# A change to a kernel

A Trainium2 kernel in raw Bass. Each change is traced through the code before it is run; then its result is given, and at the end why.

## The inputs

From the reference program:

~~~python
D_MODEL = 1024
BATCH = 1
SEQ = 256
DEPTH = 2
GRID_W = 64
CTX_LEN = 256
EPS = 1e-6
N_HEADS = 8
HEAD_DIM = 64
V_DIM = 2 * HEAD_DIM
QK_W = N_HEADS * 2 * HEAD_DIM
ATTN_W = N_HEADS * V_DIM
ROPE_HALF = HEAD_DIM // 2
ROPE_BASE = 10000.0
Q_BLOCK = 128
POOL_SIZES = (2, 4, 8, 16)
N_POOL_GROUPS = 4
POOL_W = D_MODEL
POOL_G = POOL_W // N_POOL_GROUPS
CONV_W = D_MODEL
CONV_K = 3
N_BRANCH = 3
N_MOD = 6
N_KEYS = 128
N_EXPERTS = N_KEYS * N_KEYS
PEER_HEADS = 8
PEER_TOPK = 16
PEER_QDIM = 256
PEER_HALF = PEER_QDIM // 2
PEER_CHUNK = 128
Q_OFF = 0
K_OFF = Q_OFF + QK_W
V_OFF = K_OFF + QK_W
POOL_OFF = V_OFF + ATTN_W
CIN_OFF = POOL_OFF + POOL_W
CB_OFF = CIN_OFF + CONV_W
CC_OFF = CB_OFF + CONV_W
GATE_OFF = CC_OFF + CONV_W
IN_W = GATE_OFF + N_BRANCH * D_MODEL
PLE_DIM = 256
MIX_WIDTH = D_MODEL
RET_HEAD_DIM = 128
RET_HEADS = (MIX_WIDTH // 2) // RET_HEAD_DIM
RET_WIDTH = RET_HEADS * RET_HEAD_DIM
MOBA_HEAD_DIM = 128
MOBA_WIDTH = MOBA_HEADS * MOBA_HEAD_DIM
def setup_inputs(seed=0):
    out = dict(first_inputs(seed))
    for name, value in second_inputs(seed + 1).items():
        if name != "x":
            out[name + "_2"] = value
    return out
def setup_inputs(seed=0):
    import zlib
    import numpy as np
    out = dict(_drawn_inputs(seed))
    spreads = {}
    factors = {'q_norm_g': 5.734,
     'k_norm_g': 5.631,
     'lam_vecs': 2.861,
     'attn_norm_g': 4.069,
     'pool_scale': 3.441,
     'norm_g_2': 2.954,
     'ret_norm_g_2': 6.261,
     'q_norm_g_2': 8.0,
     'k_norm_g_2': 8.0,
     'ple_norm_g_2': 15.82}
    for name, (base, spread) in spreads.items():
        noise = np.random.default_rng([zlib.crc32(name.encode()), seed]).standard_normal(out[name].shape)
        drawn = base * np.exp(spread * noise) if base else spread * noise
        out[name] = __import__('jax').numpy.asarray(drawn.astype(out[name].dtype))
    for name, factor in factors.items():
        out[name] = (out[name] * factor).astype(out[name].dtype)
    return out
~~~

## The kernel

This version passes the check below. Parts that the changes do not touch are left out, as marked.

~~~python
import math
from contextlib import ExitStack
import numpy as np
import concourse.bass as bass
from concourse import mybir
F32 = mybir.dt.float32
U32 = mybir.dt.uint32
ALU = mybir.AluOpType
ACT = mybir.ActivationFunctionType
AX_X = mybir.AxisListType.X
P = 128
BANK = 512
D = 1024
KC = D // P
SEQ = 256
NT = 2
N_HEADS, HEAD_DIM = 8, 64
GRID_W = 64
EPS = 1e-6
# ... lines 20 to 32 left out
class Counts:
# ... lines 34 to 38 left out
    def at(self, key):
# ... lines 40 to 43 left out
    def inc(self, ins, *key):
        self.n += self.step
        ins.then_inc(self.sem, self.step)
        if key:
            self.counts.put(key, self.n)
        return self.n
class Lane:
# ... lines 51 to 56 left out
    def inc(self, ins, *key):
        self.last = self.ops.inc(ins, *key)
    def until(self, signal, value):
        if self.passed.get(signal, 0) < value:
            self.e.wait_ge(signal.sem, value)
            self.passed[signal] = value
    def wait_ge(self, of, *key):
        signal = of.ops if isinstance(of, Lane) else of
        self.until(signal, signal.counts.at(key))
# ... lines 66 to 70 left out
    def mark(self, *key):
        self.ops.counts.put(key, max(self.ops.n, 1))
# ... lines 73 to 75 left out
def together(main, sides):
# ... lines 77 to 85 left out
    while due is not None:
        due = next(side, None)
class Kernel:
    def __init__(self, nc, ctx, counts, dram):
        self.nc, self.d, self.counts = nc, dram, counts
        def signal(name, step):
            return Signal(ctx.enter_context(nc.semaphore(name)), counts, step)
        self.pe = Lane("pe", nc.tensor, signal("pe_ops", 1))
        self.act = Lane("act", nc.scalar, signal("act_ops", 1))
        self.dve = Lane("dve", nc.vector, signal("dve_ops", 1))
# ... lines 96 to 104 stand in the diff
        self.lam_in = signal("lam_landed", 16)
        self.taps_in = signal("taps_landed", 16)
        self.band_in = signal("band_landed", 16)
        self.keys_in = signal("keys_landed", 16)
        self.first_q_in = signal("first_query_weights_landed", 16)
        self.ahead_in = signal("ahead_landed", 16)
        self.tables_in = signal("tables_landed", 16)
        self.p_in = signal("p_landed", 16)
        self.stored = signal("stored", 16)
        self.mods_out = [signal(f"mods_stored{g}", 16) for g in range(3)]
# ... lines 115 to 121 stand in the diff
            return ctx.enter_context(nc.sbuf_tensor(name, [P, *shape], dt))
        self.h = sb("h", 4, D)
        self.xT = sb("xT", KC, BANK)
        self.w = [sb(f"w{s}", KC * BANK) for s in range(2)]
        self.big = sb("big", 4, 4 * D)
        self.merged = sb("merged", 4, D)
# ... lines 128 to 133 stand in the diff
        self.small = sb("small", 640)
        self.tmp2 = sb("tmp2", 4, BANK)
        self.mrow = sb("mrow", BANK)
        self.smallu = sb("smallu", 96, dt=U32)
        self.ps = ctx.enter_context(nc.psum_tensor("ps", [P, 8, BANK], F32))
# ... lines 139 to 141 left out
        self.mcol = self.small[:, 320:384]
    def side_lanes(self):
        return [e.beside() for e in (self.pe, self.act, self.dve, self.pool, self.sp)]
    def ba(self, tile):
        return self.big[:, tile, 3 * D:4 * D]
    def end(self, lane, stage):
        lane.mark("end", stage, lane.name)
    def after(self, lane, stage):
        for e in self.engines:
            lane.wait_ge(e, "end", stage, e.name)
    def load_w(self, sp, s, parts, release, *key):
        if self.w_release[s]:
            sp.wait_ge(self.pe, *self.w_release[s])
        for dst, src in parts[:-1]:
            self.w_in[s].inc(sp.e.dma_start(dst, src))
        self.w_in[s].inc(sp.e.dma_start(*parts[-1]), "w", *key)
        self.w_release[s] = release
    def wk(self, s, kc=KC):
        return self.w[s][:, 0:kc * BANK].rearrange("p (k n) -> p k n", k=kc)
    def load_row(self, sp, i, row, *key, dst=None):
        n = row.shape[-1]
        dst = self.bc[:, i, 0:n] if dst is None else dst
        self.row_in[i].inc(sp.e.dma_start(dst, row.broadcast_to((P, n))), "row", *key)
    def linear_load(self, sp, name, c, source, kc=KC, last=0):
        self.load_w(sp, c % 2, [(self.wk(c % 2, kc), source(c))], (name, "mm", c, last), name, c)
    def linear_sp(self, sp, name, chunks, source, kc=KC, last=0):
        for c in range(chunks):
            self.linear_load(sp, name, c, source, kc, last)
    def linear_pe(self, pe, name, lhs, tiles, chunks, out, kc=KC, rows=P, flip=0, guard=None, beside=None):
        nb = len(tiles)
        for c in range(chunks):
            s = c % 2
            pe.wait_ge(self.w_in[s], "w", name, c)
            for i, tile in enumerate(tiles):
                b = (c + flip) % 2 * nb + i
                if c > 1:
                    pe.wait_ge(out, name, "out", c - 2, i)
                if guard:
                    guard(c, i)
                for k in range(kc):
                    ins = pe.e.matmul(self.ps[0:rows, b, :], lhs(k, tile), self.wk(s, kc)[:, k, :], start=k == 0, stop=k == kc - 1)
                pe.inc(ins, name, "mm", c, i)
            if beside:
                beside(c)
    def transposed_pe(self, pe, name, src, n_tiles, banks=8, ready=None):
# ... lines 187 to 197 left out
    def transposed_act(self, act, name, n_tiles, dst, banks=8):
# ... lines 199 to 208 left out
    def norm_act(self, act, name, tiles):
        junk = self.tmp[:, 0:2, :].rearrange("p a b -> p (a b)")
        for i, tile in enumerate(tiles):
            act.inc(act.x.activation(junk, self.h[:, tile, :], ACT.Square, accum_out=self.small[:, 8 + i:9 + i]))
        act.mark(name, "squares")
    def norm_pool(self, pool, name, n, col=8):
        s = self.small[:, col:col + n]
        pool.wait_ge(self.dve, name, "mean")
        pool.inc(pool.e.tensor_tensor(s, s, self.minus_half.broadcast_to((P, n)), ALU.pow), name, "rstd")
    def norm_dve(self, dve, name, tiles, dst, slots, modulated):
        n = len(tiles)
        gain = None
        if slots is not None:
            gain, shift = self.bc[:, slots[0], :], self.bc[:, slots[2], :]
# ... lines 223 to 228 left out
        dve.wait_ge(self.act, name, "squares")
        dve.inc(dve.x.tensor_scalar(s, s, 1.0 / D, EPS, ALU.mult, ALU.add), name, "mean")
        dve.wait_ge(self.pool, name, "rstd")
        for i, tile in enumerate(tiles):
            rstd = self.small[:, 8 + i:9 + i]
# ... lines 234 to 242 left out
    def expert_rows_sp(self, sp, l, name):
        rows = (self.d["norm2_g"][l:l + 1, :], self.mod_row(l, 0, 3)(1), self.mod_row(l, 0, 3)(0))
        for n, (row, dst) in enumerate(zip(rows, self.expert_rows())):
            self.load_row(sp, 3 + n, row, name, n, dst=dst)
    def expert_gain_dve(self, dve, name):
        gain, scale, _ = self.expert_rows()
        for i in range(3):
            dve.wait_ge(self.row_in[3 + i], "row", name, i)
        dve.inc(dve.x.scalar_tensor_tensor(out=gain, in0=scale, scalar=1.0, in1=gain, op0=ALU.add, op1=ALU.mult))
    def expert_norm_act(self, act, l, tile):
        act.wait_ge(self.dve, f"mix{l}", "added", tile)
        act.inc(act.x.activation(self.merged[:, tile, :], self.h[:, tile, :], ACT.Square, accum_out=self.small[:, 8 + tile:9 + tile]), f"norm2{l}0", "squares", tile)
    def expert_norm_pool(self, pool, name, tile):
        s = self.small[:, 8 + tile:9 + tile]
        pool.wait_ge(self.dve, name, "mean", tile)
        pool.inc(pool.e.tensor_tensor(s, s, self.minus_half, ALU.pow), name, "rstd", tile)
    def expert_norm_dve(self, dve, name, tile):
        s, out = self.small[:, 8 + tile:9 + tile], self.merged[:, tile, :]
        gain, _, shift = self.expert_rows()
        dve.wait_ge(self.act, name, "squares", tile)
        dve.inc(dve.x.tensor_scalar(s, s, 1.0 / D, EPS, ALU.mult, ALU.add), name, "mean", tile)
        dve.wait_ge(self.pool, name, "rstd", tile)
        dve.inc(dve.x.scalar_tensor_tensor(out=out, in0=self.h[:, tile, :], scalar=s, in1=gain, op0=ALU.mult, op1=ALU.mult))
        dve.inc(dve.x.tensor_tensor(out, out, shift, ALU.add), name, "normed", tile)
        if tile:
            dve.mark(name, "normed")
    def start_sp(self, sp):
        d = self.d
# ... lines 271 to 282 stand in the diff
        dve.inc(dve.e.memset(self.minus_half, -0.5))
        dve.inc(dve.e.memset(self.root_2_pi, ROOT))
        dve.inc(dve.e.memset(self.ps[:, 6:8, 0:P], 0.0))
        dve.wait_ge(self.pool, "iota")
# ... lines 287 to 289 left out
    def mods_start_sp(self, sp):
        self.c_in.inc(sp.e.dma_start(self.small[:, 32:48].rearrange("p (k s) -> p k s", s=2), self.d["c_cols"]), "c")
        self.bmod_in.inc(sp.e.dma_start(self.ident[:, :], self.d["ident"]))
        self.bmod_in.inc(sp.e.dma_start(self.small[:, 416:432], self.d["norm1_cols"]))
        self.bmod_in.inc(sp.e.dma_start(self.mrow[0:96, 0:P], self.d["b_mod"].rearrange("l (c n) -> (l c) n", n=P)), "b_mod")
    def mod_load(self, sp, n, slot):
        self.mod_slot[n] = slot
        self.load_w(sp, slot, [(self.wk(slot), self.columns("w_mod", n // 12, n % 12))], ("mod", n), "mod", n)
# ... lines 298 to 301 left out
    def mod_pe(self, pe, n):
        cT, slot, bank = self.small[:, 32:48], self.mod_slot[n], 6 + n % 2
        w = self.wk(slot)
        pe.wait_ge(self.w_in[slot], "w", "mod", n)
        if n >= 2:
            pe.wait_ge(self.act, "mod column" if (n - 2) % 12 < 4 else "mod copied", n - 2)
        for k in range(KC):
            for g in range(4):
                pe.e.matmul(self.ps[32 * g:32 * g + 2, bank, 0:P], cT[:, 2 * k:2 * k + 2], w[:, k, g * P:(g + 1) * P], start=k == 0, stop=False)
        for g in range(4):
            m = 4 * n + g
            ins = pe.e.matmul(self.ps[32 * g:32 * g + 2, bank, 0:P], self.ident[0:96, m:m + 1].broadcast_to((96, 2)), self.mrow[0:96, 0:P],
                              start=False, stop=True)
        pe.inc(ins, "mod", n)
        if 0 < n % 12 < 4:
            self.mod_turn_pe(pe, n - 1)
    def mod_turn_pe(self, pe, n):
        picked = self.ident[0:98, :].rearrange("p (g s) -> p g s", g=4)[:, :, 0:2]
        pe.wait_ge(self.act, "mod copied", n)
        ins = pe.e.matmul(self.ps[:, 6 + n % 2, P:P + 8], self.mrow[0:98, self.mod_place(n)], picked, start=True, stop=True)
        pe.inc(ins, "mod turned", n)
    def mod_out_act(self, act, n):
        l, c, at = n // 12, n % 12, self.mod_place(n)
        act.wait_ge(self.pe, "mod", n)
        if n >= 3:
            if (n - 3) % 12 < 4:
                act.wait_ge(self.pe, "mod turned", n - 3)
            else:
                act.wait_ge(self.mods_out[n % 3], "mods", n - 3)
        act.inc(act.e.copy(self.mrow[0:98, at], self.ps[0:98, 6 + n % 2, 0:P]), "mod copied", n)
        if 0 < c < 4:
            self.mod_column_act(act, n - 1)
        elif c >= 4:
            act.wait_ge(act, "mod copied", n)
            for g in range(4):
                stored = act.e.dma_start(self.d["mods"][l][:, c * BANK + g * P:c * BANK + (g + 1) * P], self.mrow[32 * g:32 * g + 2, at])
                self.mods_out[n % 3].inc(stored, *(("mods", n) if g == 3 else ()))
    def mod_column_act(self, act, n):
        first = 32 * (n // 12) + 8 * (n % 12)
        act.wait_ge(self.pe, "mod turned", n)
        act.inc(act.e.copy(self.mcol[:, first:first + 8], self.ps[:, 6 + n % 2, P:P + 8]), "mod column", n)
    def mod_columns_dve(self, dve, l):
        scale = self.mcol[:, 32 * l + 16:32 * l + 32].rearrange("p (k s) -> p k s", s=2)
        gain = self.small[:, 416 + 8 * l:424 + 8 * l].unsqueeze(2).broadcast_to((P, KC, 2))
        dve.wait_ge(self.bmod_in, "b_mod")
        dve.wait_ge(self.act, "mod column", 12 * l + 3)
        dve.inc(dve.x.scalar_tensor_tensor(out=scale, in0=scale, scalar=1.0, in1=gain, op0=ALU.add, op1=ALU.mult), "mod gain", l)
    def rstd_dve(self, dve, name, tiles, dst):
        n = len(tiles)
        s = self.small[:, 8:8 + n]
        dve.wait_ge(self.act, name, "squares")
        dve.inc(dve.x.tensor_scalar(s, s, 1.0 / D, EPS, ALU.mult, ALU.add), name, "mean")
        dve.wait_ge(self.pool, name, "rstd")
        for i, tile in enumerate(tiles):
            dve.inc(dve.x.tensor_scalar(dst(i), self.h[:, tile, :], self.small[:, 8 + i:9 + i], None, ALU.mult), name, "scaled", i)
    def modulated_pe(self, pe, name, src, n):
        for k in range(KC):
            for t in range(n):
                if not k:
                    pe.wait_ge(self.dve, name, "scaled", t)
                ins = pe.e.transpose(self.ps[:, k, t * P:(t + 1) * P], src(t)[:, k * P:(k + 1) * P], self.ident[:, :])
            pe.inc(ins, name, "turn", k)
    def modulated(self, lane, name, l, streams, dst):
        for k in range(lane is self.dve, KC, 2):
            lane.wait_ge(self.pe, name, "turn", k)
            lane.wait_ge(self.dve, "mod gain", l)
            for i, s in enumerate(streams):
                at = 32 * l + 2 * k + s
                shift, gain = self.mcol[:, at:at + 1], self.mcol[:, at + 16:at + 17]
                out, src = dst[:, k, i * SEQ:(i + 1) * SEQ], self.ps[:, k, i * SEQ:(i + 1) * SEQ]
                if lane is self.act:
                    lane.inc(lane.e.activation(out, src, ACT.Identity, scale=gain, bias=shift))
# ... lines 374 to 379 stand in the diff
    def mod_act(self, act):
        act.wait_ge(self.c_in, "c")
        act.inc(act.e.activation(self.small[:, 64:80], self.small[:, 32:48], ACT.Tanh, scale=0.5), "c tanh")
    def mod_dve(self, dve):
# ... lines 384 to 391 left out
    def norm_rope_dve(self, dve, l, tile, scratch):
# ... lines 393 to 396 left out
        dve.wait_ge(self.gain_in, "qk gain", l)
        dve.inc(dve.x.tensor_tensor(sq, qk, qk, ALU.mult))
        dve.inc(dve.x.reduce_sum(ss, sq, AX_X))
        dve.inc(dve.x.tensor_scalar(ss, ss, 1.0 / 64, EPS, ALU.mult, ALU.add), "rope", l, tile, "mean")
        dve.wait_ge(self.pool, "rope", l, tile, "rstd")
# ... lines 402 to 405 left out
    def k_norm_dve(self, dve, l, tile, scratch):
# ... lines 407 to 411 left out
        dve.inc(dve.x.tensor_scalar(ss, ss, 1.0 / 64, EPS, ALU.mult, ALU.add), "rope", l, tile, "mean")
        dve.wait_ge(self.pool, "rope", l, tile, "rstd")
# ... lines 414 to 420 left out
    def norm_rope_pool(self, pool, l, tile):
        n = 32 if tile < 2 else 16
        ss = self.small[:, 256:256 + n]
        pool.wait_ge(self.dve, "rope", l, tile, "mean")
        pool.inc(pool.e.tensor_tensor(ss, ss, self.minus_half.broadcast_to((P, n)), ALU.pow), "rope", l, tile, "rstd")
# ... lines 426 to 436 left out
    def lhs(self, k, tile):
        return self.xT[:, k, tile * P:(tile + 1) * P]
# ... lines 439 to 444 left out
    def project_act(self, act, name, tiles, first, chunks, flip=0, beside=None):
        nb = len(tiles)
        for c in range(chunks):
            for i, tile in enumerate(tiles):
                at = (first(tile) + c) * BANK
                act.wait_ge(self.pe, name, "mm", c, i)
                act.inc(act.e.copy(self.big[:, tile, at:at + BANK], self.ps[:, (c + flip) % 2 * nb + i, :]), name, "out", c, i)
            if beside:
                beside(c)
# ... lines 454 to 463 left out
    def conv_pe(self, pe, l, n, beside):
        for c in range(KC):
            s = c % 2
            view = self.w[s][:, 0:3 * D].rearrange("p (k g n) -> p k g n", k=KC, g=3)
            pe.wait_ge(self.w_in[s], "w", "conv", l, c)
# ... lines 469 to 475 left out
    def conv_act(self, act, l, n, beside):
        for c in range(KC):
            s = c % 2
            act.wait_ge(self.pe, "conv", l, "mm", c, 2)
# ... lines 480 to 483 left out
    def conv_dve(self, dve, l, streams):
# ... lines 485 to 490 left out
        for c in range(KC):
# ... lines 492 to 496 left out
            dve.wait_ge(self.pe, "conv", l, "mm", c, 1)
# ... lines 498 to 505 left out
    def gated_sp(self, sp, l, branch, product, beside=None):
# ... lines 507 to 524 left out
    def gated_pe(self, pe, l, branch, tiles, product, beside=None):
        name, n = ("gated", l, branch), len(tiles)
        for c in range(2):
            s = 0 if product == "conv" else c
            pe.wait_ge(self.w_in[s], "w", name, "gate", c)
# ... lines 530 to 538 left out
            for i, tile in enumerate(tiles):
# ... lines 540 to 543 left out
                if product == "conv":
                    pe.wait_ge(self.w_in[1], "w", name, "product", c)
# ... lines 546 to 549 left out
                else:
                    pe.wait_ge(self.w_in[2], "w", name, "product", 0)
# ... lines 552 to 560 left out
    def gated_act(self, act, l, branch, tiles, product, beside=None):
# ... lines 562 to 572 left out
    def gated_dve(self, dve, l, branch, tiles, product, first, scale_row=None, beside=None):
        name, n = ("gated", l, branch), len(tiles)
        for c in range(2):
            cols = slice(c * BANK, (c + 1) * BANK)
            for i, tile in enumerate(tiles):
# ... lines 578 to 582 left out
                src = self.big[:, tile, cols]
                if product:
                    src = self.ps[:, 4 + i, :]
# ... lines 586 to 613 left out
    def pool_act(self, act, l, streams, project):
# ... lines 615 to 617 left out
        if project:
            for c in range(2):
                for i, tile in enumerate(tiles):
                    act.wait_ge(self.pe, f"pool{l}", "mm", c, i)
                    act.inc(act.e.copy(self.ba(tile)[:, c * BANK:(c + 1) * BANK], self.ps[:, c * len(tiles) + i, :]), f"pool{l}", "out", c, i)
        for cc in range(KC):
            act.wait_ge(self.pe, "band", l, "mm", cc)
            act.inc(act.e.copy(pooledT[:, cc, 0:n], self.ps[:, cc, 0:n]), "band", l, "out", cc)
        self.gated_act(act, l, 1, tiles, "pool")
    def pool_dve(self, dve, l, streams):
        dve.wait_ge(self.row_in[3], "row", "pool scale", l)
# ... lines 629 to 646 left out
    def att_pe(self, pe, l):
        units, key = self.att_units(), ("att", l)
        nu, total = len(units), len(units) * N_HEADS // 2
        def turn(pair, s):
# ... lines 651 to 653 left out
            for i in range(2):
                for tl in range(4 if i else 2):
                    src = self.k_at(tl) if i else self.big[:, tl, 0:D]
# ... lines 657 to 696 left out
    def att_act(self, act, l):
        units, key = self.att_units(), ("att", l)
        nu, total = len(units), len(units) * N_HEADS // 2
        scale = HEAD_DIM ** -0.5
# ... lines 701 to 708 left out
        def exponentials(n):
# ... lines 710 to 713 left out
            for i in range(2):
                act.inc(act.e.activation(st["e"][:, i, :], self.ps[:, b + i, :], ACT.Exp, bias=st["m"][:, i:i + 1],
                                         scale=scale, accum_out=st["m"][:, 2 + i:3 + i]))
# ... lines 717 to 736 left out
    def att_dve(self, dve, l):
        units = self.att_units()
        nu = len(units)
        bank = lambda n: 2 * ((n + 2) % 4)
        scale = HEAD_DIM ** -0.5
# ... lines 742 to 771 left out
    def att_norm_dve(self, dve, l):
# ... lines 773 to 775 left out
        dve.wait_ge(self.gain_in, "attn gain", l)
# ... lines 777 to 780 left out
        for tile in range(n):
# ... lines 782 to 784 left out
            dve.inc(dve.x.tensor_scalar(ss, ss, 1.0 / P, EPS, ALU.mult, ALU.add), "att norm", l, tile, "mean")
            dve.wait_ge(self.pool, "att norm", l, tile, "rstd")
            dve.inc(dve.x.tensor_tensor(o, o, ss.unsqueeze(2).broadcast_to((P, 8, P)), ALU.mult))
            dve.inc(dve.x.tensor_tensor(o, o, g.unsqueeze(1).broadcast_to((P, 8, P)), ALU.mult))
    def att_norm_pool(self, pool, l):
        ss = self.small[:, 256:264]
        for tile in range(2):
            pool.wait_ge(self.dve, "att norm", l, tile, "mean")
            pool.inc(pool.e.tensor_tensor(ss, ss, self.minus_half.broadcast_to((P, 8)), ALU.pow), "att norm", l, tile, "rstd")
    def residual_sp(self, sp, name, weight, l, last):
        self.linear_sp(sp, name, 2, lambda c: self.columns(weight, l, c), last=last)
    def residual_dve(self, dve, name, tiles):
        nb = len(tiles)
        for c in range(2):
            cols = slice(c * BANK, (c + 1) * BANK)
            for i, tile in enumerate(tiles):
                hh, bank = self.h[:, tile, cols], self.ps[:, c * nb + i, :]
                dve.wait_ge(self.pe, name, "mm", c, i)
                dve.inc(dve.x.tensor_tensor(hh, hh, bank, ALU.add), name, "out", c, i)
    def mod_row(self, l, s, base=0):
# ... lines 805 to 810 stand in the diff
        kv(0)
        self.mod_load(sp, 5, 2)
        kv(1)
        self.mod_load(sp, 6, 2)
        kv(2)
        kv(3)
        self.mod_load(sp, 7, 2)
        self.norm_rope_sp(sp, 0)
        self.conv_sp(sp, 0, lambda c: c and self.mod_load(sp, 7 + c, 2))
        self.gated_sp(sp, 0, 2, "conv", lambda step: step or self.mod_load(sp, 15, 2))
# ... lines 821 to 837 left out
    def first_w(self):
        return self.big[:, 2, 0:2 * D].rearrange("p (k n) -> p k n", k=KC)
    def mixT(self):
        return self.big[:, 1, 2 * D:4 * D].rearrange("p (k t) -> p k t", k=KC)
# ... lines 842 to 855 stand in the diff
                pe.wait_ge(self.act, "mod copied", mod_in[c, i])
        def between(c):
# ... lines 858 to 864 stand in the diff
        pe.wait_ge(self.dve, "conv", 0, "out", KC - 1)
        self.gated_pe(pe, 0, 2, [0, 1], "conv")
        self.end(pe, "convolved0")
        self.after(pe, "convolved0")
# ... lines 869 to 880 left out
            pe.inc(ins, f"mT{l}", "turn", 2 * tile + half)
    def mix_product_pe(self, pe, l, tile, c):
        pe.wait_ge(self.w_in[c], "w", f"mix{l}", c)
# ... lines 884 to 888 left out
        pe.inc(ins, f"mix{l}", "mm", c, tile)
    def mix_pe(self, pe, l):
        name = ("gated", l, 0)
        self.after(pe, ("att", l))
        for tile in range(2):
            for c in range(2):
                pe.wait_ge(self.w_in[c], "w", name, "gate", c)
                for k in range(KC):
                    ins = pe.e.matmul(self.ps[:, 2 * tile + c, :], self.lhs(k, tile), self.wk(c)[:, k, :], start=k == 0, stop=k == KC - 1)
# ... lines 898 to 903 left out
        self.mix_product_pe(pe, l, 1, 0)
        if l:
            self.bias_pe(pe)
    def layer0_act(self, act):
# ... lines 908 to 920 stand in the diff
        self.mod_column_act(act, 15)
        act.wait_ge(self.dve, "rope done", 0)
        self.gated_act(act, 0, 2, [0, 1], "conv")
        self.end(act, "convolved0")
# ... lines 925 to 933 left out
            act.wait_ge(self.pe, f"mT{l}", "turn", 2 * tile + half)
# ... lines 935 to 938 left out
    def gate0_act(self, act, l, tile, c):
# ... lines 940 to 943 left out
        act.inc(act.e.activation(self.gate0_at(tile, c), self.ps[:, 2 * tile + c, :], ACT.Tanh, scale=0.5), name, "tanh", c, tile)
    def mix_act(self, act, l):
# ... lines 946 to 948 left out
        self.gate0_act(act, l, 1, 0)
        self.mix_turned_act(act, l, 0)
        self.gate0_act(act, l, 1, 1)
        self.mix_turned_act(act, l, 1)
# ... lines 953 to 961 stand in the diff
        self.gated_dve(dve, 0, 2, [0, 1], "conv", True)
        self.end(dve, "convolved0")
        self.after(dve, "convolved0")
        self.pool_dve(dve, 0, 1)
# ... lines 966 to 979 left out
    def mix_residual_dve(self, dve, l, tile, c):
        cols = slice(c * BANK, (c + 1) * BANK)
        hh, t = self.h[:, tile, cols], self.tmp[:, tile, :]
        dve.wait_ge(self.pe, f"mix{l}", "mm", c, tile)
        dve.inc(dve.x.tensor_tensor(t, self.ps[:, 2 * tile + c, :], self.bc[:, 0, cols], ALU.mult))
        dve.inc(dve.x.tensor_tensor(hh, hh, t, ALU.add), *((f"mix{l}", "added", tile) if c else ()))
    def mix_dve(self, dve, l):
        self.att_norm_dve(dve, l)
        dve.mark("att normed", l)
# ... lines 989 to 993 left out
        self.mix_residual_dve(dve, l, 0, 1)
        self.expert_norm_dve(dve, f"norm2{l}0", 0)
    def mix_last_dve(self, dve, l):
# ... lines 997 to 1003 stand in the diff
        self.end(pool, "pooled0")
        self.end(pool, ("att", 0))
        self.att_norm_pool(pool, 0)
        self.expert_norm_pool(pool, "norm200", 0)
    def layer1_sp(self, sp):
# ... lines 1009 to 1012 left out
        self.mod_load(sp, 16, 2)
# ... lines 1014 to 1122 left out
        for turn in range(KC):
# ... lines 1124 to 1129 left out
    def ahead_pe(self, pe):
        xT, place = self.aheadT(), self.ahead_place()
        proj_w, conv_w = self.ahead_w()
        for turn in range(KC):
            yield turn / KC
            pe.wait_ge(self.w_in[0], "w", "ahead proj", turn)
# ... lines 1136 to 1144 left out
            pe.wait_ge(self.w_in[1], "w", "ahead conv", turn)
# ... lines 1146 to 1153 left out
    def ahead_act(self, act):
        place = self.ahead_place()
        for turn in range(KC):
# ... lines 1157 to 1165 left out
            dst = self.d["ahead"].rearrange("t p n -> p t n")[:, :, turn * BANK:(turn + 1) * BANK]
# ... lines 1167 to 1179 left out
        for turn in range(KC):
# ... lines 1181 to 1193 left out
    def side_plan(self, name, stages, first, last):
        total = sum(time for _, time, _ in stages)
        plan, at, n = {"emptied": []}, first, 0
        for stage, time, by in stages:
# ... lines 1198 to 1200 left out
            at, n = at + length, n + len(by)
        self.plans[name] = plan
    def slot(self, name, stage, share, lag=0):
        at, length, _ = self.plans[name][stage]
# ... lines 1205 to 1208 left out
        use = self.plans[name][stage][2] + n
# ... lines 1210 to 1216 left out
    def side_linear_sp(self, sp, name, stage, chunks, source, slots=(0, 1)):
# ... lines 1218 to 1220 left out
    def side_linear_pe(self, pe, name, stage, chunks, lhs, slots=(0, 1), first=0, n_all=None):
        n_all = n_all or 2 * chunks
        for c in range(chunks):
            s = slots[c % 2]
            for i in range(2):
                n = first + 2 * c + i
                for k in range(KC):
                    if k % 2 == 0:
                        yield self.slot(name, stage, (n + k / KC) / n_all)
                    if k == 0:
                        pe.wait_ge(self.w_in[s], "w", name, stage, c)
# ... lines 1232 to 1234 left out
    def side_copied_act(self, act, name, stage, chunks, dst, n_all=None):
# ... lines 1236 to 1251 left out
    def side_gated_pe(self, pe, name, stage, product, lhs, turned, ready=None):
        parts = 2 if product else 1
        for c in range(2):
            s = 1 if product else c
            for i in range(2):
                n = 2 * parts * c + i
                for k in range(KC):
                    if k % 2 == 0:
                        yield self.slot(name, stage, (n + k / KC) / (4 * parts))
                    if k == 0:
                        pe.wait_ge(self.w_in[s], "w", name, stage, "gate", c)
# ... lines 1263 to 1301 left out
    def side_gated_dve(self, dve, name, stage, product, sg, merged, src, first, scale_row=None):
# ... lines 1303 to 1379 left out
    def ctx_views(self):
        flat = self.big[:, :, :].rearrange("p a n -> p (a n)")
        early = flat[:, 12288:14336]
        tmp = self.tmp[:, :, :].rearrange("p a b -> p (a b)")
# ... lines 1384 to 1386 left out
        return dict(early=turned(early), q=lambda i: early[:, i * D:(i + 1) * D], k=lambda i: self.big[:, 2 + i, 2 * D:3 * D],
# ... lines 1388 to 1394 left out
                    gain=self.small[:, 512:576], ss=self.small[:, 256:288], att_gain=self.small[:, 128:256])
# ... lines 1396 to 1419 left out
    def ctx_pe(self, pe):
        name, v = "ctx", self.ctx_views()
        lhs = lambda k, i: v["xT"][:, k, i * P:(i + 1) * P]
# ... lines 1423 to 1516 left out
            dve.inc(dve.x.tensor_tensor(q(n), q(n), v["gain"].unsqueeze(1).broadcast_to((P, 8, 64)), ALU.mult))
# ... lines 1518 to 1566 left out
    def ctx_att_act(self, act):
        name, v = "ctx", self.ctx_views()
        bank = lambda u: self.side_bank(name, "att", 3 * (u // 2) + 1 + u % 2)
# ... lines 1570 to 1577 left out
        for u in range(16):
# ... lines 1579 to 1589 left out
            for a in range(2):
                act.inc(act.e.activation(v["e"][i][:, a, :], self.ps[:, bank(u), a * SEQ:(a + 1) * SEQ], ACT.Exp, bias=v["m"][i][:, a:a + 1],
                                         scale=HEAD_DIM ** -0.5, accum_out=v["m"][i][:, 2 + a:3 + a]))
# ... lines 1593 to 1600 left out
    def ctx_att_dve(self, dve):
        name, v = "ctx", self.ctx_views()
        scale, lam = HEAD_DIM ** -0.5, self.small[:, 80:84]
# ... lines 1604 to 1630 left out
    def peer_views(self):
# ... lines 1632 to 1635 left out
        v = dict(cand=flat[:, 0:256], cand2=flat[:, 256:512], hot=flat[:, 512:1024].rearrange("p (i k j) -> p i k j", i=2, k=TOPK),
# ... lines 1637 to 1645 left out
                 xT=self.tmp2[:, :, :].rearrange("p a b -> p (a b)").rearrange("p (k t) -> p k t", k=KC),
# ... lines 1647 to 1693 left out
                pe.inc(ins, f"{name} xT", "turn", 2 * tile + half)
# ... lines 1695 to 1756 left out
        for at, (kind, e) in enumerate(self.peer_order()):
# ... lines 1758 to 1789 left out
                act.wait_ge(self.pe, f"{name} xT", "turn", 2 * tile + half)
                act.inc(act.e.copy(p["xT"][:, 4 * half:4 * half + 4, tile * P:(tile + 1) * P],
                                   self.ps[:, (2 if tile else 4) + half, :].rearrange("p (k t) -> p k t", k=4)), f"{name} xT", "turned", 2 * tile + half)
# ... lines 1793 to 1813 left out
        for at, (kind, e) in enumerate(self.peer_order()):
# ... lines 1815 to 1879 left out
        dve.inc(dve.x.scalar_tensor_tensor(out=g2, in0=g2, scalar=1.0, in1=x, op0=ALU.add, op1=ALU.mult), name, "weights", part)
# ... lines 1881 to 1888 left out
        dve.inc(dve.x.tensor_tensor(out, w, p["mask"].unsqueeze(1).unsqueeze(1).broadcast_to(shape), ALU.mult), name, "diag", part)
# ... lines 1890 to 1900 left out
    def peer_dve(self, dve, l, stream, ahead=False):
# ... lines 1902 to 1921 left out
        for at, (kind, e) in enumerate(self.peer_order()):
# ... lines 1923 to 1943 left out
            dve.inc(dve.e.tensor_tensor_reduce(out=row, in0=row, in1=p["xc"], scale=1.0, scalar=0.0, op0=ALU.mult, op1=ALU.add,
                                               accum_out=p["hid"][tile][:, e % P:e % P + 1]), name, "dot", e)
# ... lines 1946 to 1955 left out
        for at, (kind, e) in enumerate(order):
# ... lines 1957 to 2000 left out
        self.bias = self.big[:, 2, 2048:4096]
# ... lines 2002 to 2026 left out
        part, turn, s = c // 4, (c % 4) // 2, c % 2
# ... lines 2028 to 2109 left out
        junk = self.tmp[:, 0:2, :].rearrange("p a b -> p (a b)")
# ... lines 2111 to 2140 left out
            dve.inc(dve.x.tensor_scalar(ss, ss, 1.0 / P, EPS, ALU.mult, ALU.add), "qk 2", i, t, "mean")
# ... lines 2142 to 2159 left out
        dve.inc(dve.x.tensor_scalar(s, s, 1.0 / D, EPS, ALU.mult, ALU.add), "ple norm", i, "mean")
# ... lines 2161 to 2179 left out
        pool.inc(pool.e.tensor_tensor(s, s, self.minus_half.broadcast_to((P, n)), ALU.pow), *key, "rstd")
# ... lines 2181 to 2297 left out
        mean = self.small[:, 392 + 4 * pair:396 + 4 * pair].rearrange("p (t s) -> p t s", t=2)
# ... lines 2299 to 2306 left out
        dve.inc(dve.x.tensor_scalar(ss, ss, 1.0 / P, EPS, ALU.mult, ALU.add), "ret norm", i, pair, "mean")
# ... lines 2308 to 2321 left out
        sp = self.sp
# ... lines 2323 to 2475 left out
def program(nc, arrays, known):
    dram = {n: nc.dram_tensor(f"in_{n}", a.shape, mybir.dt.from_np(a.dtype), kind="ExternalInput").ap() for n, a in arrays.items()}
    dram["mods"] = nc.dram_tensor("mods", (2, 2, 6 * D), F32).ap()
    dram["ahead"] = nc.dram_tensor("ahead", (NT, P, 4 * D), F32).ap()
    dram["ahead_conv"] = nc.dram_tensor("ahead_conv", (KC, P, SEQ), F32).ap()
    dram["line"] = nc.dram_tensor("line", (4, BANK), F32).ap()
# ... lines 2482 to 2496 left out
~~~

## The check

Each version is built for the chip and then run in the instruction-level simulator with its race detector on. The run must end, and the outputs must be finite and agree with the reference within bounds. A version can fail by a data race, a semaphore race, a deadlock, NaN or inf, wrong values, a read of memory that it has not written, or a refusal by the build. The simulator fills memory that was never written with NaN and refuses most reads of bytes that still belong to an earlier tile.

## Change 1, to the kernel above

~~~diff
--- before.py
+++ after.py
@@ -96,9 +96,10 @@
         self.pool = Lane("pool", nc.gpsimd, signal("pool_ops", 1))
         self.sp = Lane("sp", nc.sync, signal("sp_ops", 1))
         self.engines = (self.pe, self.act, self.dve, self.pool)
-        self.w_in = [signal(f"weights_landed{s}", 16) for s in range(3)]
+        self.w_in = [signal(f"weights_landed{s}", 16) for s in range(4)]
         self.row_in = [signal(f"row_landed{s}", 16) for s in range(6)]
         self.start_in = signal("start_landed", 16)
+        self.ctx_in = signal("ctx_landed", 16)
         self.c_in = signal("c_landed", 16)
         self.bmod_in = signal("b_mod_landed", 16)
         self.gain_in = signal("gain_landed", 16)
@@ -115,7 +116,7 @@
         self.proj_out = signal("proj_stored", 16)
         self.conv_out_sem = signal("conv_stored", 16)
         self.gathered = [signal(f"gathered{s}", 16) for s in range(RING)]
-        self.w_release, self.mod_slot = [None, None, None], {}
+        self.w_release, self.mod_slot = [None] * 4, {}
         self.plans, self.beside_call = {}, {}
         self.slots = {ring: {row: at % ring for at, row in enumerate(self.peer_order())} for ring in (RING, RING_BESIDE)}
         def sb(name, *shape, dt=F32):
@@ -128,6 +129,7 @@
         self.bb = sb("bb", 16 * 256)
         self.bc = sb("bc", 6, D)
         self.w.append(self.bc[:, 0:4, :].rearrange("p a b -> p (a b)"))
+        self.w.append(self.bb[:, :])
         self.tmp = sb("tmp", 4, BANK)
         self.ident = sb("ident", P)
         self.rope = sb("rope", 2, 4, 32)
@@ -271,12 +273,11 @@
         self.mods_start_sp(sp)
         self.mod_load(sp, 0, 0)
         self.mod_load(sp, 1, 1)
-        for dst, src in [(self.rope[:, :, :, :], d["rope"]), (self.small[:, 312:316], d["mask"]),
-                         (self.h[:, 0:2, :], d["x"].rearrange("b (t p) d -> p (b t) d", p=P))]:
+        for dst, src in [(self.rope[:, :, :, :], d["rope"]), (self.small[:, 312:316], d["mask"])]:
             self.start_in.inc(sp.e.dma_start(dst, src))
-        self.start_in.inc(sp.e.dma_start(self.h[:, 2:4, :], d["ctx"].rearrange("b (t p) d -> p (b t) d", p=P)), "start")
+        self.start_in.inc(sp.e.dma_start(self.h[:, 0:2, :], d["x"].rearrange("b (t p) d -> p (b t) d", p=P)), "start")
         self.mod_load(sp, 2, 2)
-        self.mod_load(sp, 3, 1)
+        self.mod_load(sp, 3, 3)
     def start_pool(self, pool):
         pool.inc(pool.e.iota(self.smallu[:, 64:80], pattern=[[1, TOPK]], base=0, channel_multiplier=0), "iota")
     def start_dve(self, dve):
@@ -374,6 +375,52 @@
                 else:
                     lane.inc(lane.e.tensor_scalar(out, src, gain, shift, ALU.mult, ALU.add))
         lane.mark(name, "modulated", lane.name)
+    def first_lane(self, k):
+        return self.act if k % 4 < 2 else self.dve
+    def first_bank(self, stream, k):
+        return 4 + k // 2 % 2 if stream else 2 + k // 2
+    def first_norm_act(self, act, stream):
+        junk = self.tmp[:, 0:2, :].rearrange("p a b -> p (a b)")
+        for tile in (2 * stream, 2 * stream + 1):
+            act.inc(act.x.activation(junk, self.h[:, tile, :], ACT.Square, accum_out=self.small[:, 8 + tile:9 + tile]))
+        act.mark(f"norm0{stream}", "squares")
+    def first_scaled_dve(self, dve, stream):
+        name, s = f"norm0{stream}", self.small[:, 8 + 2 * stream:10 + 2 * stream]
+        dve.wait_ge(self.act, name, "squares")
+        dve.inc(dve.x.tensor_scalar(s, s, 1.0 / D, EPS, ALU.mult, ALU.add), name, "mean")
+        dve.wait_ge(self.pool, name, "rstd")
+        for tile in (2 * stream, 2 * stream + 1):
+            dve.inc(dve.x.tensor_scalar(self.ba(tile), self.h[:, tile, :], self.small[:, 8 + tile:9 + tile], None, ALU.mult), name, "scaled", tile)
+    def first_turn_pe(self, pe, stream, ks):
+        for k in ks:
+            if stream and k >= 4:
+                pe.wait_ge(self.first_lane(k), "norm01", "modulated", k - 4 | 1)
+            for i in range(2):
+                tile = 2 * stream + i
+                pe.wait_ge(self.dve, f"norm0{stream}", "scaled", tile)
+                at = k % 2 * SEQ + i * P
+                ins = pe.e.transpose(self.ps[:, self.first_bank(stream, k), at:at + P], self.ba(tile)[:, k * P:(k + 1) * P], self.ident[:, :])
+            pe.inc(ins, f"norm0{stream}", "turn", k)
+    def first_modulated(self, lane, stream, ks):
+        for k in ks:
+            if self.first_lane(k).name != lane.name:
+                continue
+            lane.wait_ge(self.pe, f"norm0{stream}", "turn", k | 1)
+            lane.wait_ge(self.dve, "mod gain", 0)
+            at = 2 * k + stream
+            shift, gain = self.mcol[:, at:at + 1], self.mcol[:, at + 16:at + 17]
+            out = self.xT[:, k, stream * SEQ:(stream + 1) * SEQ]
+            src = self.ps[:, self.first_bank(stream, k), k % 2 * SEQ:(k % 2 + 1) * SEQ]
+            if lane is self.act:
+                ins = lane.e.activation(out, src, ACT.Identity, scale=gain, bias=shift)
+            else:
+                ins = lane.e.tensor_scalar(out, src, gain, shift, ALU.mult, ALU.add)
+            lane.inc(ins, f"norm0{stream}", "modulated", k)
+    def first_lhs(self, pe):
+        def lhs(k, tile):
+            pe.wait_ge(self.first_lane(k), f"norm0{tile // 2}", "modulated", k)
+            return self.lhs(k, tile)
+        return lhs
     def modulated_ready(self, pe, name):
         pe.wait_ge(self.act, name, "modulated", "act")
         pe.wait_ge(self.dve, name, "modulated", "dve")
@@ -805,6 +852,7 @@
         return lambda i: self.d["mods"][l, s:s + 1, (base + i) * D:(base + i + 1) * D]
     def layer0_sp(self, sp):
         self.linear_load(sp, "q0", 0, lambda c: self.w_cols(0, c * BANK), last=1)
+        self.ctx_in.inc(sp.e.dma_start(self.h[:, 2:4, :], self.d["ctx"].rearrange("b (t p) d -> p (b t) d", p=P)), "ctx rows")
         self.mod_load(sp, 4, 2)
         self.linear_load(sp, "q0", 1, lambda c: self.w_cols(0, c * BANK), last=1)
         kv = lambda c: self.linear_load(sp, "kv0", c, lambda c: self.w_cols(0, (2 + c) * BANK), last=3)
@@ -842,14 +890,20 @@
     def layer0_pe(self, pe):
         pe.wait_ge(self.bmod_in, "b_mod")
         pe.wait_ge(self.dve, "c silu")
-        for n in range(4):
+        for n in range(3):
             self.mod_pe(pe, n)
+        self.first_turn_pe(pe, 0, range(KC))
+        self.mod_pe(pe, 3)
         self.mod_turn_pe(pe, 3)
-        pe.wait_ge(self.act, "mod column", 3)
-        self.modulated_pe(pe, "norm0", self.ba, 4)
-        self.modulated_ready(pe, "norm0")
-        self.linear_pe(pe, "q0", self.lhs, [0, 1], 2, self.act, beside=lambda c: self.mod_pe(pe, 4 + c))
+        lhs = self.first_lhs(pe)
+        def between_q(c, i):
+            if (c, i) == (1, 0):
+                self.first_turn_pe(pe, 1, range(4))
+            elif (c, i) == (1, 1):
+                self.first_turn_pe(pe, 1, range(4, KC))
+        self.linear_pe(pe, "q0", lhs, [0, 1], 2, self.act, guard=between_q, beside=lambda c: self.mod_pe(pe, 4 + c))
         pe.wait_ge(self.act, "q0", "out", 1, 1)
+        pe.wait_ge(self.dve, "norm01", "modulated", KC - 1)
         mod_in = {(0, 2): 4, (0, 3): 5, (2, 2): 6}
         def bank_empty(c, i):
             if (c, i) in mod_in:
@@ -858,7 +912,7 @@
             if c % 2:
                 pe.wait_ge(self.act, "kv0", "out", c - 1, 3)
                 self.mod_pe(pe, 6 + c // 2)
-        self.linear_pe(pe, "kv0", self.lhs, [0, 1, 2, 3], 4, self.act, flip=1, guard=bank_empty, beside=between)
+        self.linear_pe(pe, "kv0", lhs, [0, 1, 2, 3], 4, self.act, flip=1, guard=bank_empty, beside=between)
         pe.wait_ge(self.act, "kv0", "out", 3, 3)
         self.conv_pe(pe, 0, SEQ, lambda c: self.mod_pe(pe, 8 + c))
         self.mod_turn_pe(pe, 15)
@@ -908,13 +962,27 @@
         for n in range(2):
             self.mod_out_act(act, n)
         act.wait_ge(self.start_in, "start")
-        self.norm_act(act, "norm0", [0, 1, 2, 3])
+        self.first_norm_act(act, 0)
         for n in range(2, 4):
             self.mod_out_act(act, n)
         self.mod_column_act(act, 3)
-        self.modulated(act, "norm0", 0, (0, 1), self.xT)
-        self.project_act(act, "q0", [0, 1], lambda tile: 0, 2, beside=lambda c: self.mod_out_act(act, 4 + c))
-        act.wait_ge(self.dve, "norm0", "modulated", "dve")
+        self.first_modulated(act, 0, range(KC))
+        act.wait_ge(self.ctx_in, "ctx rows")
+        self.first_norm_act(act, 1)
+        def between_q(c, i):
+            if c == 0 and i == 1:
+                self.mod_out_act(act, 4)
+                self.first_modulated(act, 1, range(4))
+            elif c == 1 and i == 0:
+                self.first_modulated(act, 1, range(4, KC))
+            elif c == 1:
+                self.mod_out_act(act, 5)
+        for c in range(2):
+            for i in range(2):
+                act.wait_ge(self.pe, "q0", "mm", c, i)
+                act.inc(act.e.copy(self.big[:, i, c * BANK:(c + 1) * BANK], self.ps[:, c * 2 + i, :]), "q0", "out", c, i)
+                between_q(c, i)
+        act.wait_ge(self.dve, "norm01", "modulated", KC - 1)
         act.inc(act.x.copy(self.ctx_views()["early"], self.xT[:, :, SEQ:2 * SEQ]))
         self.project_act(act, "kv0", [0, 1, 2, 3], self.kv_chunk, 4, flip=1, beside=lambda c: c % 2 and self.mod_out_act(act, 6 + c // 2))
         self.conv_act(act, 0, SEQ, lambda c: self.mod_out_act(act, 8 + c))
@@ -953,9 +1021,12 @@
         self.expert_norm_act(act, l, 0)
     def layer0_dve(self, dve):
         dve.wait_ge(self.start_in, "start")
-        self.rstd_dve(dve, "norm0", [0, 1, 2, 3], self.ba)
+        self.first_scaled_dve(dve, 0)
         self.mod_columns_dve(dve, 0)
-        self.modulated(dve, "norm0", 0, (0, 1), self.xT)
+        self.first_modulated(dve, 0, range(KC))
+        dve.wait_ge(self.ctx_in, "ctx rows")
+        self.first_scaled_dve(dve, 1)
+        self.first_modulated(dve, 1, range(KC))
         dve.wait_ge(self.act, "kv0", "out", 3, 3)
         self.conv_dve(dve, 0, 1)
         dve.mark("rope done", 0)
@@ -997,7 +1068,8 @@
         self.mix_residual_dve(dve, l, 1, 1)
         self.expert_norm_dve(dve, f"norm2{l}0", 1)
     def layer0_pool(self, pool):
-        self.norm_pool(pool, "norm0", 4)
+        self.norm_pool(pool, "norm00", 2)
+        self.norm_pool(pool, "norm01", 2, 10)
         for tile in range(4):
             self.norm_rope_pool(pool, 0, tile)
         self.end(pool, "convolved0")
~~~

### Trace

1. Hunks in order.
 - Signals: `w_in` grows from 3 to 4 and `ctx_in` is new. `w_release` has 4 entries.
 - `w[3]` is a view of `bb`.
 - `start_sp`: only rope, mask and x count on `start_in`. Mod 3 goes to slot 3.
 - New helpers norm the x and ctx streams separately: stats in `small` 8..11, PSUM banks 2..5 (x) and 4..5 (ctx), `xT` halves.
 - `layer0_sp`: ctx into `h[:, 2:4]` after q0 chunk 0.
 - `layer0_pe`: x turns before mod 3, ctx turns inside q0, `lhs` with waits.
 - `layer0_act` and `layer0_dve`: matching order.
 - `layer0_pool`: two norms, columns 8 and 10.

2. Slot 3 size and landing. `bb` holds 16*256 = 4096 floats, and `wk(3)` needs KC*BANK = 4096. `w_release[3]` is None, so mod 3 loads with no wait. `mod_pe(3)` waits `w_in[3]` at 16. Could another use of `bb` overlap? `start_sp` writes it nowhere else. Later SP loads follow `kv(0)`, whose release is a q0 "mm", issued on PE after mod 3. DVE reaches its conv only after `act, "kv0", "out", 3, 3`. Users of `bb` in omitted lines cannot be checked directly, but the printed chains put the layer's later work after mod 3.

3. Releases of the other slots. q0 chunk 0 takes slot 0 after ("mod", 0), q0 chunk 1 takes slot 1 after ("mod", 1), and mod 4 takes slot 2 after ("mod", 2). Moving mod 3 off slot 1 therefore leaves each release matched with its last reader.

4. Loads. `start_in` now reaches 48 with key "start" on the third DMA, so the wait demands all three. Ctx lands on `ctx_in` at 16; ACT waits it before `first_norm_act(act, 1)` and DVE before `first_scaled_dve(dve, 1)`. Both readers of `h[:, 2:4]` are covered.

5. Stats. For stream 0 ACT writes columns 8 and 9, DVE forms the mean on 8:10, and `norm_pool("norm00", 2)` raises 8:10. For stream 1 the columns are 10:12 with `col=10`. DVE waits "squares", the pool waits "mean", DVE waits "rstd". Names agree: `norm00` and `norm01`. The scaled keys are tiles 0,1 and 2,3, and PE waits `tile = 2 * stream + i`, the same numbers.

6. PE's opening. Mods 0, 1, 2 use banks 6, 7, 6; mod 2 waits "mod column" 0, which ACT makes inside `mod_out_act(1)`. The x turns then wait for the scaled rows; ACT squares x after `mod_out_act(1)`, needing nothing later from PE. Mod 3 waits "mod column" 1, made in `mod_out_act(2)`. `mod_turn_pe(3)` waits "mod copied" 3, from `mod_out_act(3)`, which itself waits "mod turned" 0 and, for column 2, "mod turned" 2 issued within mod 3. No cycle. DVE's `mod_columns_dve` waits column 3 and precedes its modulation; PE's x turns wait only on scaling, earlier on DVE.

7. x stream banks: k = 0,1 bank 2 (ACT); 2,3 bank 3 (DVE); 4,5 bank 4 (ACT); 6,7 bank 5 (DVE). Can PE write k = 1 while ACT reads k = 0 in the same bank? The lane waits turn `k | 1`, so both halves are written first. The Trainium skill's PSUM page makes any two engines on one bank and quadrant a collision; here each bank has one reader, after its writer.

8. q0. Chunk 0 uses banks 0,1 and chunk 1 uses 2,3. In chunk 0 `lhs` waits the modulated key of every k = 0..7 of stream 0, so all reads of banks 2..5 are complete before chunk 1 writes 2,3 or ctx turns write 4,5. The lane for the wait is `first_lane(k)`, the same that produces the key.

9. ctx turns. At (1, 0) k = 0,1 go to bank 4 and 2,3 to bank 5. At (1, 1) k = 4 needs `k - 4 | 1`, which Python parses as (k - 4) | 1 = 1; k = 5 gives 1, k = 6 and 7 give 3. Thus bank 4 is rewritten after ACT has read k = 0 and 1, bank 5 after DVE has read 2 and 3. Those lanes count in order; the skill's PSUM page calls ScalarE and VectorE queues strict FIFO.

10. Deadlock around q0. ACT copies (0,0), (0,1), does mod 4, then waits ctx turn 1. PE issues mod 4 (column 2 already made) and the turns of guard (1,0) without awaiting an ACT step beyond the ctx squares, which precede the q0 copies. ACT then copies (1,0), which PE issued after those turns. PE's guard (1,1) needs ACT k = 1, already earlier. ACT waits turns 5, then copies (1,1), then mod 5. DVE needs turns 3 and 7 only. SP's chunk 1 load waits mod 1 and its predecessor mod 2. Everything advances.

11. kv0 chunk 0 with flip 1 writes banks 4..7, yet `lhs` for tile 0 waits only on stream 0. Could bank 4 still be read by ACT? PE first waits `self.act, "q0", "out", 1, 1`, and ACT issues that copy after `first_modulated(act, 1, range(4, KC))`. Bank 5 is closed by the wait on `"norm01", "modulated", KC - 1`; 7 % 4 = 3 makes that lane DVE. Banks 6,7 wait mods 4 and 5 copied through `mod_in`. Chunk 1's banks 0..3 are free once q0 out (1,1) is done.

12. SBUF. ctx modulation writes `xT` columns 256..511 while q0 reads 0..255. `early` is `big[:, 3, 0:2D]`, apart from `ba(3)` at 3D:4D; its copy waits DVE k = 7, and ACT's own parts go through `act.x`, the form used before. kv0 outputs follow kv0 matmuls, which follow the ctx turns on PE, so any overlap with `ba` is ordered.

13. Operands. The gain in `mcol` waits "mod gain" on both lanes, and that follows column 3. `at = 2 * k + stream` equals the old index with l = 0. Pool touches SBUF only, as the skill demands. The q0 copy destination `c * BANK` equals the former `(first(tile) + c) * BANK`.

14. Weighing: the removed waits (column 3, `modulated_ready`) each have a replacement for the banks now used. The riskiest new access is kv0's write of bank 4 after ACT's ctx read, closed by the wait on q0 out (1,1). Remaining doubt lies in omitted users of `bb` and of the old `norm0` keys. The forecast is a pass.

Verdict before the run: it passes the check (chance of passing: 84 in 100).

### Result

The version passed the check. It also gave the right result on a Trainium2 chip.

## Why change 1 passed

A near version failed with a data race:

~~~text
PsumBankConflict: PSUM bank conflict (core 0): PE WRITE(ps) and the earlier Activation READ(ps) both use PSUM bank 4, partitions 0-31, and nothing orders them: the earlier instruction is Activation instruction #26 and engine PE is only synchronized with Activation instructions through #25.
Prior Instruction I-8115 : ACT Activation out=[dt.float32@xT_set+768:[[4096, 128], [1, 256]]] in=[dt.float32@ps_set+2304:[[4096, 128], [1, 256]], dt.float32@small_set+323:[[640, 128], [1, 1]], dt.float32@small_set+339:[[640, 128], [1, 1]], 0] func=ActivationFunctionType.Identity  update:S[act_ops]++1
[cut]
~~~

From that version to this one:

~~~diff
--- before.py
+++ after.py
@@ -395,5 +395,5 @@
         for k in ks:
             if stream and k >= 4:
-                pe.wait_ge(self.first_lane(k), "norm01", "modulated", k - 4)
+                pe.wait_ge(self.first_lane(k), "norm01", "modulated", k - 4 | 1)
             for i in range(2):
                 tile = 2 * stream + i
@@ -904,4 +904,5 @@
         self.linear_pe(pe, "q0", lhs, [0, 1], 2, self.act, guard=between_q, beside=lambda c: self.mod_pe(pe, 4 + c))
         pe.wait_ge(self.act, "q0", "out", 1, 1)
+        pe.wait_ge(self.dve, "norm01", "modulated", KC - 1)
         mod_in = {(0, 2): 4, (0, 3): 5, (2, 2): 6}
         def bank_empty(c, i):
~~~

The change packs two turned chunks into each PSUM bank, so a bank can be half read when it is rewritten. `first_bank(1, k)` gives bank 4 for k = 0, 1, 4, 5 and bank 5 for 2, 3, 6, 7. PE's rewrite for k = 4 must therefore wait for both reads of the pair. `pe.wait_ge(self.first_lane(k), "norm01", "modulated", k - 4 | 1)` does this: Python reads it as (k - 4) | 1, so k = 4 and 5 wait for chunk 1 on ACT, and k = 6 and 7 for chunk 3 on DVE.

The near version waited for `k - 4`, so chunk 0 only at k = 4. Its message names ACT instruction #26 reading `ps_set+2304`, which is 4 × 512 + 256: bank 4, second half. Its output `xT_set+768` is 512 + 256, and its shift at `small_set+323` is 320 + 2 × 1 + 1. Together they mean chunk 1 of the context stream. PE was synchronized only through #25, likely the read of chunk 0.

The PE write is not printed. It is likely the k = 4 transpose, which starts in the bank's first half. The rule comes from the message and the Trainium skill's PSUM page: two engines on one bank and quadrant must be ordered, even at disjoint columns.

The trace in hindsight. The forecast was right. Step 9 decided it: it evaluated `k - 4 | 1` for k = 4 to 7 and matched each result to the lane that reads the bank. The near version's message, on bank 4 and ACT, confirms that this is the deciding wait; the diff's other added wait is on DVE, for bank 5, and the message does not concern it. Step 14 called kv0's write of bank 4 the riskiest access; step 11 had closed that one as well.



Steps 2 and 14 left open the unseen users of `bb` and of the old `norm0` keys. The build and the simulator run found no fault in either, and the chip run gave the right result.

To carry over. When two chunks share a PSUM bank, check that the wait before the bank's rewrite covers the last read of the whole pair, not only the read of the half being overwritten.
